# A change to a kernel

A Trainium2 kernel in raw Bass. Each change is traced through the code before it is run; then its result is given, and at the end why.

## The inputs

From the reference program:

~~~python
D_MODEL = 1024
BATCH = 1
SEQ = 512
DEPTH = 1
HEAD_DIM = 64
SWA_Q_HEADS = 8
SWA_KV_HEADS = 2
SWA_GROUP = SWA_Q_HEADS // SWA_KV_HEADS
WINDOW = 128
DIFF_HEADS = 4
DIFF_V_DIM = 2 * HEAD_DIM
SWA_WIDTH = SWA_Q_HEADS * HEAD_DIM
DIFF_WIDTH = DIFF_HEADS * DIFF_V_DIM
MIX_WIDTH = SWA_WIDTH + DIFF_WIDTH
QA_COLS = SWA_Q_HEADS * HEAD_DIM
KA_COLS = SWA_KV_HEADS * HEAD_DIM
VA_COLS = SWA_KV_HEADS * HEAD_DIM
QB_COLS = DIFF_HEADS * 2 * HEAD_DIM
KB_COLS = DIFF_HEADS * 2 * HEAD_DIM
VB_COLS = DIFF_HEADS * DIFF_V_DIM
IN_COLS = QA_COLS + KA_COLS + VA_COLS + QB_COLS + KB_COLS + VB_COLS
IN_SPLITS = (QA_COLS, QA_COLS + KA_COLS, QA_COLS + KA_COLS + VA_COLS,
             QA_COLS + KA_COLS + VA_COLS + QB_COLS,
             QA_COLS + KA_COLS + VA_COLS + QB_COLS + KB_COLS)
Q_BLOCK = 128
D_FF = 4 * D_MODEL
CONV_WIDTH = 3
EPS = 1e-6
N_HEADS = 16
ATTN_WIDTH = N_HEADS * HEAD_DIM
KV_LATENT = 128
IDX_HEADS = 8
IDX_DIM = 64
TOPK_MAX = 256
RNN_WIDTH = 1024
def setup_inputs(seed=0):
    out = dict(first_inputs(seed))
    for name, value in second_inputs(seed + 1).items():
        if name != "x":
            out[name + "_2"] = value
    return out
def setup_inputs(seed=0):
    import zlib
    import numpy as np
    out = dict(_drawn_inputs(seed))
    spreads = {}
    factors = {'diff_lq1': 8.0,
     'conv_b': 2.714,
     'norm_gain_2': 6.655,
     'b_merge_2': 37.799,
     'kv_norm_gain_2': 8.0,
     'idx_ln_gain_2': 8.0,
     'idx_ln_bias_2': 8.0,
     'conv_b_2': 24.26,
     'b_rg_a_2': 64.0,
     'b_rg_x_2': 64.0,
     'final_norm_gain_2': 31.111}
    for name, (base, spread) in spreads.items():
        noise = np.random.default_rng([zlib.crc32(name.encode()), seed]).standard_normal(out[name].shape)
        drawn = base * np.exp(spread * noise) if base else spread * noise
        out[name] = __import__('jax').numpy.asarray(drawn.astype(out[name].dtype))
    for name, factor in factors.items():
        out[name] = (out[name] * factor).astype(out[name].dtype)
    return out
~~~

## The kernel

This version passes the check below. Parts that the changes do not touch are left out, as marked.

~~~python
from contextlib import ExitStack
import concourse.bass as bass
from concourse import mybir
F32 = mybir.dt.float32
F32R = mybir.dt.float32r
I32 = mybir.dt.int32
ALU = mybir.AluOpType
ACT = mybir.ActivationFunctionType
AX_X = mybir.AxisListType.X
P = 128
S = 512
D = 1024
DC = D // P
NB = S // P
HD = 64
# ... lines 16 to 20 left out
EPS = 1e-6
# ... lines 22 to 26 left out
STAGES = [("in1", 3), ("fill1", 6), ("out1", 4), ("up0", 8), ("up1", 8), ("dn0", 4), ("up2", 8), ("dn1", 4),
          ("up3", 8), ("dn2", 4), ("dn3", 4), ("in2a", 7), ("xr", 4), ("rg", 8), ("wr", 4),
          ("ga", 4), ("mga", 4), ("ap", 4), ("out2", 4)]
FIRST, NPANELS = {}, 0
for _name, _n in STAGES:
    FIRST[_name] = (NPANELS, _n)
# ... lines 33 to 38 stand in the diff
FILL_TILES = [(6, 10), (14, 15), (7, 11), (16, 17), (8, 12), (9, 13)]
PAIR_HEADS = [(j, SWA_PAIRS + j) for j in range(SWA_PAIRS)]
COLS, NCOLS = {}, 0
for _name, _n in [("attn_pre", 8), ("swa_out", 4), ("subln", 1), ("attn_post", 8), ("ffn_pre", 8),
                  ("cw0", 64), ("cw1", 64), ("cw2", 64), ("cb", 64), ("ffn_post", 8), ("norm2", 8),
# ... lines 44 to 53 left out
def build(nc, panels, xT, cols_in, lamv_in, wi_in, rgw_in, uk_in, uv_in, outT):
    spill = nc.dram_tensor("x2_spill", (P, DC, S), F32, kind="Internal").ap()
    with ExitStack() as ctx:
        KB = 1024
        ARENA0 = 16512 + 32
        def at(name, shape, kb, dt=F32):
            size = 4
            for n in shape[1:]:
                size *= n
            assert kb * KB + size <= 207.5 * KB, (name, kb, size)
            return nc.alloc_sbuf_tensor_at(name, shape, dt, offset=ARENA0 + int(kb * KB))
        def sem(name):
            return ctx.enter_context(nc.semaphore(name))
        XT = at("XT", [P, DC, S], 0)
        XH = at("XH", [P, DC, S], 16, F32R)
        XL = at("XL", [P, DC, S], 32, F32R)
        WH = at("WH", [P, 2, DC, 256], 48, F32R)
        WL = at("WL", [P, 2, DC, 256], 64, F32R)
        RAW = at("RAW", [P, 2, DC * 256], 80)
        PROJ = at("PROJ", [P, 18, S], 96)
        VA = at("VA", [P, NB, P], 132)
        VB = at("VB", [P, DIFF_HEADS, NB, P], 134)
        MIX = at("MIX", [P, DC, S], 142)
        SQ1 = at("SQ1", [P, DC, S], 142)
        NDS = at("NDS", [P, 256], 158)
        NECF = at("NECF", [P, S], 159)
        PD = [at(f"PD{k}", [P, 2, S], 162 + 4 * k) for k in range(3)]
        PTD = at("PTD", [P, 2, NB, S], 174)
        PTW = at("PTW", [P, 2, 2, NB * 256], 174)
# ... lines 83 to 92 stand in the diff
        SQF = at("SQF", [P, DC, S], 96)
        QT = at("QT", [P, 8, S], 96)
        CKV = at("CKV", [P, 2, S], 112)
# ... lines 96 to 99 left out
        GA = at("GA", [P, 8, S], 150)
        MGA = [at(f"MGA{k}", [P, 2, S], kb) for k, kb in enumerate((4, 134, 138, 146))]
        OLO = at("OLO", [P, 8, S], 96, F32R)
        QI = at("QI", [P, 4, S], 150)
# ... lines 104 to 113 left out
        MD = at("MD", [P, 1152], 166)
# ... lines 115 to 128 left out
        SQ2 = at("SQ2", [P, DC, S], 118)
        COL = at("COL", [P, NCOLS], 196)
        EC = at("EC", [P, S], 198)
        IDN = at("IDN", [P, P], 200)
        O1024 = at("O1024", [P, P], 200.5)
# ... lines 134 to 143 stand in the diff
        SMN = [0]
        def small(n):
            SMN[0] += n
            assert SMN[0] <= 240
            return SM[:, SMN[0] - n:SMN[0]]
# ... lines 149 to 152 left out
        HALF_B = small(16)
        HALF_M = small(16)
# ... lines 155 to 161 left out
        M8 = small(24)
        WX = small(32)
        NM3 = small(6)
        DEN3 = small(6)
        RTL = small(1)
# ... lines 167 to 172 stand in the diff
        loaded_b2 = sem("loaded_b2")
        loaded_wi = sem("loaded_wi")
        spilled = sem("spilled")
# ... lines 176 to 179 left out
        w_lo = sem("w_lo")
        panel_done = sem("panel_done")
        evac = sem("evac")
        consts = sem("consts")
        act_step = sem("act_step")
        dve_step = sem("dve_step")
        named = {}
        def once(name):
            if name not in named:
                named[name] = sem(name)
            return named[name]
# ... lines 191 to 223 left out
        def _(pool):
# ... lines 225 to 234 left out
            pool.affine_select(out=EC[:], in_=dist_i, compare_op=ALU.is_ge, fill=FAR,
                               base=(NB - 1) * P, pattern=[[-1, S]], channel_multiplier=1).then_inc(consts, 1)
            pool.wait_ge(consts, 6)
            pool.affine_select(out=PD[1][:, 0, 0:256], in_=EC[:, 2 * P:], compare_op=ALU.is_ge, fill=FAR,
                               base=-1, pattern=[[1, 256]], channel_multiplier=-1).then_inc(consts, 1)
            pool.memset(O512[:], 1.0 / 512).then_inc(consts, 1)
            pool.memset(O128[:], 1.0 / 128).then_inc(consts, 1)
            for p in range(2, NPANELS):
# ... lines 243 to 246 left out
                if LO_ON_DVE[p - 1]:
                    pool.wait_ge(w_lo, p)
                for q in range(4):
                    piece = slice(512 * q, 512 * q + 512)
                    ins = pool.tensor_tensor(WL[:, s].rearrange("p a b -> p (a b)")[:, piece], RAW[:, s, piece],
                                             WH[:, s].rearrange("p a b -> p (a b)")[:, piece].bitcast(F32), ALU.subtract)
# ... lines 253 to 259 stand in the diff
                order = [(m, c) for m in range(2) for c in range(DC)]
                if ready is not None:
                    order = [(m, c) for c in range(DC) for m in range(2)]
                for m, c in order:
                    if ready is not None and m == 0:
                        pe.wait_ge(ready[0], ready[1] + c + 1)
                    ms = slice(m * P, (m + 1) * P)
                    o = PG[:, 2 * s + m, :]
# ... lines 268 to 273 stand in the diff
                if piece == 0:
                    pe.wait_ge(w_lo, p + 1)
                    pe.wait_ge(evac, p - 1)
                passes = [(m, c, w, x) for m in range(2) for c in range(DC) for w, x in ((WH, XH), (WH, XL), (WL, XH))]
                for n in range(6 * piece, 6 * piece + 6):
                    m, c, w, x = passes[n]
                    mm = pe.matmul(PG[:, 2 * s + m, :], w[:, s, c, m * P:(m + 1) * P], x[:, c, :],
# ... lines 281 to 291 stand in the diff
            def mean_square(name, parts, bank=1, warm=0):
                for k, (signal, value, tile) in enumerate(parts):
                    if warm and k == 2:
                        keep_warm(8)
                    pe.wait_ge(signal, value)
                    mm = pe.matmul(PX[:, bank, :], O1024[:], tile, start=(k == 0), stop=(k == len(parts) - 1))
                mm.then_inc(once(name + "_sum"), 1)
            def keep_warm(n):
                for _ in range(n):
                    pe.matmul(PX[:, 3, 0:P], O1024[:], O1024[:], start=True, stop=True)
            def gemm_sums(name, norm, src, xh=XH, xl=XL, ready=None):
                gemm(name, xh, xl, ready)
                acc, sq = once(norm + "_acc"), once(norm + "_sq")
                mean_square(norm, [(acc, 1, src[:, 0, :]), (acc, 1, src[:, 1, :]), (sq, 4, src[:, 6, :]), (sq, 4, src[:, 7, :])],
# ... lines 306 to 315 stand in the diff
            gemm_norm("in1", "n1", SQ1, "x1_split")
            def turn_values(t, bank):
                tile = 5 if t == 0 else 13 + t
                for b in range(NB):
                    mm = pe.transpose(PX[:, bank, b * P:(b + 1) * P], PROJ[:, tile, b * P:(b + 1) * P], IDN[:])
                mm.then_inc(once("v_turned"), 1)
            def fill_piece(n):
# ... lines 323 to 326 left out
                if piece == 0:
                    pe.wait_ge(w_lo, p + 1)
# ... lines 329 to 338 left out
                elif piece == 7:
                    mm.then_inc(panel_done, 1)
                elif n in (44, 45):
# ... lines 342 to 351 stand in the diff
                if half == 0:
                    if t % 4 == 0:
                        pe.wait_ge(w_lo, p + 1)
# ... lines 355 to 361 left out
                if half == 1:
                    mm.then_inc(panel_done if t % 4 == 3 else once("low_tile"), 1)
            def high_chunk(c, tiles):
                p = FIRST["out1"][0] + 2
                if c == 4:
                    pe.wait_ge(w_lo, p + 1)
# ... lines 368 to 420 left out
            def mix_sums(k):
                tiles = range(4) if k == 0 else [3 + k]
# ... lines 423 to 474 left out
            mix_sums(4)
            high_chunk(6, range(4))
# ... lines 477 to 500 stand in the diff
                    pe.wait_ge(once(pre + "_copied"), u)
                for m in range(maps):
# ... lines 503 to 517 stand in the diff
                    o = PX[0:8, 0, :]
                    pe.matmul(o, WIH[:, c, :], XH[:, c, :], start=(c == 0), stop=False)
                    pe.matmul(o, WIL[:, c, :], XH[:, c, :], start=False, stop=False)
                    mm = pe.matmul(o, WIH[:, c, :], XL[:, c, :], start=False, stop=(c == DC - 1))
                mm.then_inc(once("wx_ready"), 1)
            def kv_sums():
                pe.wait_ge(evac, FIRST["in2a"][0] + 1)
# ... lines 525 to 527 left out
            def ln_sums():
                pe.wait_ge(once("ln_sq"), 1)
                pe.matmul(PX[:, 2, :], O128[:], CSQ[:, 1, :], start=True, stop=True).then_inc(once("ln_sum"), 1)
            def turns():
                pe.wait_ge(once("wxt"), 1)
                pe.wait_ge(once("ln_x"), 1)
# ... lines 534 to 540 stand in the diff
                qb, j = u // IDX_HEADS + 1, u % IDX_HEADS
                n = (qb + 1) * P
                rows = slice((j % 2) * HD, (j % 2) * HD + HD)
# ... lines 544 to 548 left out
                pe.matmul(PG[:, u % 4, 0:n], ql, KIH[rows, 0:n], start=False, stop=True).then_inc(once("idx_s"), 1)
# ... lines 550 to 650 left out
        def _(act):
            step_ = Count(act_step)
# ... lines 653 to 655 left out
            def hi_ahead(p):
                act.wait_ge(panel_done, p + 1)
                if p + 2 < NPANELS:
                    hi(p + 2, p % 2, (p + 2) // 2)
            def hi_stage(name, skip=0):
                p0, n = FIRST[name]
                q0 = p0 + skip
                with act.Fori(0, (n - skip) // 2) as i:
                    for b in range(2):
                        act.wait_ge(panel_done, i * 2 + (q0 + b + 1))
# ... lines 666 to 668 left out
            def hi_squares(name, norm, dst, src):
                p0 = FIRST[name][0]
                for k in range(4):
                    hi_ahead(p0 + k)
                    if k == 3:
                        act.activation(ES[:, 0:1], EPST, ACT.Ln)
                    act.wait_ge(evac, p0 + k + 1)
# ... lines 676 to 687 stand in the diff
                        .then_inc(once(name + "_sq"), 1)
            def split(name, ready, src, cname=None, dst=XH, tiles=range(DC)):
                for c in tiles:
                    if ready is not None:
                        act.wait_ge(once(ready), c + 1)
                    if cname is None:
                        act.activation(dst[:, c, :], src[:, c, :], ACT.Copy).then_inc(once(name), 1)
                    else:
                        act.activation(dst[:, c, :], src[:, c, :], ACT.Copy, scale=col(cname, c)).then_inc(once(name), 1)
            for k in (1, 3):
                act.dma_start(XT[:, 2 * k:2 * k + 2, :], xT_chunks(k)).then_inc(loaded_x[k], 16)
# ... lines 699 to 714 left out
            def copy_values(t, bank):
                act.wait_ge(once("v_turned"), t + 1)
                dst = VA[:].rearrange("p a b -> p (a b)") if t == 0 else VB[:, t - 1].rearrange("p a b -> p (a b)")
                act.activation(dst, PX[:, bank, :], ACT.Copy).then_inc(once("v_copied"), 1)
            def att_exp(w):
# ... lines 720 to 722 left out
                for m in range(2):
                    ins = act.activation(PD[s][:, m, 0:n], PD[s][:, m, 0:n], ACT.Exp, bias=NM3[:, 2 * s + m:2 * s + m + 1],
                                         scale=-1.0, accum_out=DEN3[:, 2 * s + m:2 * s + m + 1])
# ... lines 726 to 777 left out
                    copy_values({9: 1, 10: 2, 16: 3, 17: 4}[w], 1)
            mix_hi(3)
            mix_square(4)
# ... lines 781 to 797 stand in the diff
            def up(q):
                p0 = FIRST[f"up{q}"][0]
                def conv0(c, k, b, p):
                    act.wait_ge(evac, p + 1)
                    for m in range(2):
                        ins = act.activation(C[:, b, m, :], U[:, b, m, :], ACT.Identity,
                                             bias=col("cb", k + 32 * m), scale=col("cw2", k + 32 * m))
                    ins.then_inc(once("conv0"), 1)
                def a_hi(c, n, b):
                    act.wait_ge(once("a_ready"), n)
                    act.activation(AH[:, q % 2, c, :] if isinstance(c, int) else
                                   AH[:, q % 2, bass.ds(c, 1), :].rearrange("p a n -> p (a n)"),
                                   Z[:, b, :], ACT.Copy).then_inc(once("a_hi"), 1)
                def tanh(n, b):
                    act.wait_ge(once("inner"), n)
                    act.activation(Z[:, b, :], Z[:, b, :], ACT.Tanh, scale=0.7978845608028654).then_inc(once("tanh"), 1)
                def panel(i, b, first):
                    p = i * 2 + (p0 + b)
                    c = i * 2 + b
                    n = c + 8 * q
                    act.wait_ge(panel_done, p + 1)
                    hi(None, (p0 + b) % 2, i + (p0 + b + 2) // 2)
                    conv0(c, n, b, p)
                    if not first:
                        a_hi(c - 1, n, 1 - b)
                    tanh(n + 1, b)
# ... lines 824 to 829 left out
            up(0)
            up(1)
            hi_stage("dn0")
            up(2)
# ... lines 834 to 841 stand in the diff
            act.dma_start(spill, XT[:]).then_inc(spilled, 16)
            factor("n5", R[:])
            act.wait_ge(loaded_wi, 16)
            act.activation(WIH[:], WIR[:], ACT.Copy).then_inc(once("wi_hi"), 1)
            p0 = FIRST["in2a"][0]
            for t in range(7):
                hi_ahead(p0 + t)
                if t == 1:
                    act.wait_ge(evac, p0 + 1)
                    act.activation(CSQ[:, 0, :], CKV[:, 0, :], ACT.Square).then_inc(once("kv_sq"), 1)
                if t == 2:
                    factor("kv", CSQ[:, 0, :])
                    act.wait_ge(once("ln_x"), 1)
                    act.activation(CSQ[:, 1, :], KC[:], ACT.Square).then_inc(once("ln_sq"), 1)
# ... lines 856 to 874 left out
            def conv0(t):
                if t >= 2:
                    act.wait_ge(once("rg_ix"), t - 1)
                for m in range(2):
                    act.activation(XC[:, t % 2, m, :], XR[:, 2 * t + m, :], ACT.Identity, bias=col("rb", 2 * t + m),
                                   scale=col("rw", 24 + 2 * t + m)).then_inc(once("rg_conv0"), 1)
# ... lines 881 to 890 left out
            for t in range(4):
# ... lines 892 to 902 left out
                for m in range(2):
                    ins = act.activation(i_[:, m, :], PX[:, 2 + m, :], ACT.Tanh,
                                         bias=HALF_B[:, 8 + 2 * t + m:8 + 2 * t + m + 1], scale=0.5)
# ... lines 906 to 925 left out
            for t in range(4):
                for m in range(2):
                    ins = act.activation(GA[:, 2 * t + m, :], GA[:, 2 * t + m, :], ACT.Tanh,
                                         bias=HALF_M[:, 8 + 2 * t + m:9 + 2 * t + m], scale=0.5)
# ... lines 930 to 941 left out
            def mla_exp(u):
# ... lines 943 to 945 left out
                for m in range(2):
                    ins = act.activation(PM[s][:, m, 0:n], PM[s][:, m, 0:n], ACT.Exp,
                                         bias=NM3[:, 2 * s + m:2 * s + m + 1], scale=SLOPES_2[2 * g + m],
# ... lines 949 to 993 left out
        def _(dve):
            step_ = Count(dve_step)
            def link(ins):
                step_(ins)
                dve.wait_ge(dve_step, step_.n)
# ... lines 999 to 1017 left out
            def lo(s, hi_count):
                dve.wait_ge(w_hi, hi_count)
                dve.tensor_tensor(WL[:, s].rearrange("p a b -> p (a b)"), RAW[:, s, :],
                                  WH[:, s].rearrange("p a b -> p (a b)").bitcast(F32), ALU.subtract).then_inc(w_lo, 1)
            def lo_ahead(p):
                if p + 2 < NPANELS and LO_ON_DVE[p + 2]:
                    if not LO_ON_DVE[p + 1]:
                        dve.wait_ge(w_lo, p + 2)
                    lo(p % 2, p + 3)
            def evac_sums(name, norm, sq, out):
                p0 = FIRST[name][0]
                for k in range(4):
                    dve.wait_ge(panel_done, p0 + k + 1)
                    out(k, psum_of(p0 + k), k % 2).then_inc(evac, 1)
                    lo_ahead(p0 + k)
                    if k == 2:
                        add_pairs(norm, sq, 2)
            def evac_stage(name, out, p0=None):
                p0, n = FIRST[name]
                def step(p, k, b, i):
                    dve.wait_ge(panel_done, p + 1)
                    out(k, psum_of(p0 + b), b).then_inc(evac, 1)
                    if name in LO_STAGES:
                        lo((p0 + b) % 2, p + 3)
                pairs(dve, name, step)
            def two(buf, k, off=0):
                if isinstance(k, int):
                    return buf[:, 2 * k + off:2 * k + off + 2, :]
                return buf[:, bass.ds(k * 2 + off, 2), :]
# ... lines 1047 to 1096 left out
            for k in range(3):
                dve.wait_ge(panel_done, k + 1)
                if k < 2:
                    for t in range(2):
                        ins = dve.scalar_tensor_tensor(out=PROJ[:, 2 * k + t, :], in0=PG[:, 2 * (k % 2) + t, :],
                                                       scalar=QSC[:, 2 * k + t:2 * k + t + 1], in1=R[:],
                                                       op0=ALU.mult, op1=ALU.mult)
                else:
                    ins = dve.tensor_tensor(two(PROJ, k), psum_of(k), rr(), ALU.mult)
                ins.then_inc(evac, 1)
            def att_logits(w):
# ... lines 1108 to 1115 left out
                for m in range(2):
# ... lines 1117 to 1120 left out
                    dve.tensor_tensor_reduce(out=PD[s][:, m, 0:n], in0=dist, in1=PG[:, 2 * (w % 2) + m, 0:n],
                                             scale=-slope, scalar=first, op0=ALU.add, op1=ALU.min,
                                             accum_out=NM3[:, 2 * s + m:2 * s + m + 1]).then_inc(once("att_logits"), 1)
            def att_probs(w):
# ... lines 1125 to 1132 left out
                else:
# ... lines 1134 to 1136 left out
                    ins = dve.scalar_tensor_tensor(out=PD[s][:, 0, 0:n], in0=PD[s][:, 0, 0:n], scalar=den[:, 0:1],
                                                   in1=PD[s][:, 1, 0:n], op0=ALU.mult, op1=ALU.subtract)
                ins.then_inc(once("att_probs"), 1)
            def fill1_out(k, m):
# ... lines 1141 to 1145 left out
                if 6 <= tile < 10:
                    ins = dve.scalar_tensor_tensor(out=PROJ[:, tile, :], in0=PX[:, 2, :], scalar=SCALE / SLOPES_1[2 + tile],
                                                   in1=R[:], op0=ALU.mult, op1=ALU.mult)
                else:
                    ins = dve.tensor_tensor(PROJ[:, tile, :], PX[:, 2, :], R[:], ALU.mult)
# ... lines 1151 to 1197 left out
                    mix_lo((w - 21) // NB)
            mix_scale(3)
            diff_out(3)
# ... lines 1201 to 1244 stand in the diff
                p0 = FIRST[f"up{q}"][0]
                def one(buf, c):
                    return buf[:, q % 2, c, :] if isinstance(c, int) else \
# ... lines 1248 to 1258 left out
                def panel(i, b, first):
                    p = i * 2 + (p0 + b)
                    c = i * 2 + b
                    n = c + 8 * q
                    dve.wait_ge(panel_done, p + 1)
                    dve.tensor_tensor(U[:, b], psum_of(p0 + b), rr(), ALU.mult).then_inc(evac, 1)
                    if not first:
                        a_mult(n, 1 - b)
                    lo((p0 + b) % 2, p + 3)
                    dve.wait_ge(evac, p + 1)
                    dve.wait_ge(once("conv0"), n + 1)
                    for m in range(2):
                        step_(dve.scalar_tensor_tensor(out=C[:, b, m, 1:], in0=U[:, b, m, 0:S - 1], scalar=col("cw1", n + 32 * m),
                                                       in1=C[:, b, m, 1:], op0=ALU.mult, op1=ALU.add))
                    dve.wait_ge(dve_step, step_.n)
                    for m in range(2):
                        step_(dve.scalar_tensor_tensor(out=C[:, b, m, 2:], in0=U[:, b, m, 0:S - 2], scalar=col("cw0", n + 32 * m),
                                                       in1=C[:, b, m, 2:], op0=ALU.mult, op1=ALU.add))
                    dve.wait_ge(dve_step, step_.n)
                    link(dve.scalar_tensor_tensor(out=Z[:, b, :], in0=C[:, b, 0, :], scalar=0.044715, in1=C[:, b, 0, :],
                                                  op0=ALU.mult, op1=ALU.mult))
                    dve.scalar_tensor_tensor(out=Z[:, b, :], in0=Z[:, b, :], scalar=1.0, in1=C[:, b, 0, :],
                                             op0=ALU.add, op1=ALU.mult).then_inc(once("inner"), 1)
                    if not first:
                        a_lo(c - 1, n, 1 - b)
                panel(0, 0, True)
                panel(0, 1, False)
                base, per = step_.n, 12
                with dve.Fori(1, 4) as i:
                    step_.n = i * per + (base - per)
                    panel(i, 0, False)
                    panel(i, 1, False)
                step_.n = base + 3 * per
                a_mult(8 * q + 8, 1)
# ... lines 1293 to 1306 stand in the diff
            for t in range(7):
                if t == 1:
                    dve.wait_ge(once("wi_hi"), 1)
                    dve.tensor_tensor(WIL[:], WIR[:], WIH[:].bitcast(F32), ALU.subtract).then_inc(once("wi_split"), 2)
                dve.wait_ge(panel_done, p0 + t + 1)
                dst = CKV[:] if t == 0 else two(QI, t - 1) if t < 3 else two(QT, t - 3)
                dve.tensor_tensor(dst, psum_of(p0 + t), rr(), ALU.mult).then_inc(evac, 1)
                if t == 2:
                    dve.wait_ge(once("wx_ready"), 1)
                    dve.scalar_tensor_tensor(out=WXT[0:8, :], in0=PX[0:8, 0, :], scalar=IDX_HEADS ** -0.5 * HD ** -0.5,
                                             in1=R[0:8, :], op0=ALU.mult, op1=ALU.mult).then_inc(once("wxt"), 1)
                    dve.wait_ge(once("ln_mean"), 1)
                    dve.wait_ge(evac, p0 + 1)
                    dve.scalar_tensor_tensor(out=KC[:], in0=PX[:, 3, :], scalar=-1.0, in1=CKV[:, 1, :],
                                             op0=ALU.mult, op1=ALU.add).then_inc(once("ln_x"), 1)
# ... lines 1322 to 1340 left out
            OFF = {1: 0, 2: 256, 3: 640}
            for u in range(24):
                qb, j = u // 8 + 1, u % 8
                n = (qb + 1) * P
                acc = MD[:, OFF[qb]:OFF[qb] + n]
# ... lines 1346 to 1362 left out
            def rg_conv(t):
                xc = XC[:, t % 2]
                dve.wait_ge(once("rg_conv0"), 2 * t + 2)
                for d in (1, 2, 3):
                    for m in range(2):
                        ins = dve.scalar_tensor_tensor(out=xc[:, m, d:], in0=XR[:, 2 * t + m, 0:S - d],
# ... lines 1369 to 1462 left out
            def mla_logits(u):
# ... lines 1464 to 1470 left out
                for m in range(2):
                    dve.tensor_tensor_reduce(out=PM[s][:, m, 0:n], in0=dist, in1=PG[:, 2 * (u % 2) + m, 0:n],
                                             scale=1.0, scalar=-3e38, op0=ALU.add, op1=ALU.max,
                                             accum_out=MX3[:, 2 * s + m:2 * s + m + 1]).then_inc(once("mla_logits"), 1)
# ... lines 1475 to 1539 left out
def kernel(**inputs):
# ... lines 1541 to 1545 left out
    def panel(w):
        n = w.shape[1] // 256
        return w.reshape(8, 128, n, 256).transpose(2, 1, 0, 3).reshape(n, 128, 2048)
# ... lines 1549 to 1554 left out
    def quarters(w):
        return np.stack([w[512 * k:512 * k + 512, 512 * n:512 * n + 512].reshape(4, 128, 512).transpose(1, 0, 2).reshape(128, 2048)
                         for k in range(2) for n in range(2)])
    up = a["w_up"].reshape(1024, 2, 32, 128).transpose(0, 2, 1, 3).reshape(1024, 8192)
    w2 = a["w_in_2"]
    off = np.cumsum([0, 1024, 128, 512, 64, 8, 1024, 1024, 1024, 2048])
    q2, ckv, qi, ki, wi, ga, xr, gr, mg = (w2[:, off[i]:off[i + 1]] for i in range(9))
# ... lines 1562 to 1568 stand in the diff
        panel(np.concatenate([ckv, ki, ki], 1)), panel(qi), panel(q2), panel(xr), inter(gr, mg[:, 1024:]), panel(a["w_rnn_proj_2"]),
        panel(ga), panel(mg[:, :1024]), panel(a["w_attn_proj_2"]), panel(a["w_out_2"]),
    ], 0)
# ... lines 1572 to 1575 left out
    col = np.concatenate([
# ... lines 1577 to 1601 left out
~~~

## The check

Each version is built for the chip and then run in the instruction-level simulator with its race detector on. The run must end, and the outputs must be finite and agree with the reference within bounds. A version can fail by a data race, a semaphore race, a deadlock, NaN or inf, wrong values, a read of memory that it has not written, or a refusal by the build. The simulator fills memory that was never written with NaN and refuses most reads of bytes that still belong to an earlier tile.

## Change 1, to the kernel above

~~~diff
--- before.py
+++ after.py
@@ -33,6 +33,7 @@
     NPANELS += _n
 LO_STAGES = ("up0", "up1", "dn0", "up2", "dn1", "up3", "dn2", "dn3", "rg")
 LO_ON_DVE = [True] * 2 + [False] * (NPANELS - 2)
+LO_ON_DVE[FIRST["in2a"][0]] = LO_ON_DVE[FIRST["in2a"][0] + 1] = True
 for _name in LO_STAGES:
     for _p in range(FIRST[_name][0], FIRST[_name][0] + FIRST[_name][1]):
         LO_ON_DVE[_p] = True
@@ -83,10 +84,11 @@
         MR = at("MR", [P, S], 194)
         MSQ = at("MSQ", [P, DC, S], 96)
         Y1 = at("Y1", [P, DC, S], 142)
+        Y4 = at("Y4", [P, NB, 2 * S], 162)
         SQY = at("SQY", [P, DC, S], 96)
         AH = at("AH", [P, 2, DC, S], 96, F32R)
         AL = at("AL", [P, 2, DC, S], 128, F32R)
-        FA = at("FA", [P, DC, S], 160)
+        F4 = at("F4", [P, NB, 2 * S], 160)
         U = at("U", [P, 2, 2, S], 176)
         C = at("C", [P, 2, 2, S], 184)
         Z = at("Z", [P, 2, S], 192)
@@ -134,10 +136,16 @@
         O512 = at("O512", [P, P], 203)
         O128 = at("O128", [P, P], 203.5)
         R = at("R", [P, S], 201)
+        DG = at("DG", [P, 2, P], 180)
         LV = at("LV", [P, 4, HD], 205)
         SM = at("SM", [P, 240], 206)
         PG = ctx.enter_context(nc.psum_tensor("PG", [P, 4, S], F32))
         PX = ctx.enter_context(nc.psum_tensor("PX", [P, 4, S], F32))
+        BANKS = {"n2": [PX[:, 1, :], PX[:, 0, :], PX[:, 2, :], PG[:, 1, :], PX[:, 3, :], PG[:, 0, :]],
+                 "n4": [PX[:, 0, :], PX[:, 1, :], PX[:, 2, :], PX[:, 3, :], PG[:, 0, :], PG[:, 1, :]]}
+        for banks in BANKS.values():
+            banks += banks[:2]
+        TURN = {"n2": 0, "n4": 1}
         def col(name, k, n=1):
             return COL[:, COLS[name] + k:COLS[name] + k + n] if isinstance(k, int) else \
                 COL[:, bass.ds(k + COLS[name], n)]
@@ -167,6 +175,11 @@
         KSC = small(8)
         NSL = small(MLA_HEADS)
         WORD = small(1)
+        SSA = small(NB)
+        SSB = small(NB)
+        MSV = small(NB)
+        MSR = small(NB)
+        RTK = small(3 * NB)
         loaded_x = [sem(f"loaded_x{k}") for k in range(4)]
         loaded_lam = sem("loaded_lam")
         loaded_c = sem("loaded_c")
@@ -253,7 +266,7 @@
                 ins.then_inc(w_lo, 1)
         @block.tensor
         def _(pe):
-            def one_panel(p, s, xh=XH, xl=XL, ready=None):
+            def one_panel(p, s, xh=XH, xl=XL, ready=None, chunk_done=None):
                 pe.wait_ge(w_lo, p + 1)
                 if not (isinstance(p, int) and p < 2):
                     pe.wait_ge(evac, p - 1)
@@ -268,6 +281,8 @@
                     pe.matmul(o, WH[:, s, c, ms], xh[:, c, :], start=(c == 0), stop=False)
                     pe.matmul(o, WH[:, s, c, ms], xl[:, c, :], start=False, stop=False)
                     mm = pe.matmul(o, WL[:, s, c, ms], xh[:, c, :], start=False, stop=(c == DC - 1))
+                    if chunk_done is not None and m == 1 and c < 2:
+                        chunk_done(c)
                 mm.then_inc(panel_done, 1)
             def panel_piece(p, piece):
                 s = p % 2
@@ -281,11 +296,11 @@
                                    start=(n % 24 == 0), stop=(n % 24 == 23))
                 if piece == 7:
                     mm.then_inc(panel_done, 1)
-            def gemm(name, xh=XH, xl=XL, ready=None, after={}):
+            def gemm(name, xh=XH, xl=XL, ready=None, after={}, chunk_done=None):
                 p0, _ = FIRST[name]
                 peeled = 1 + max([-1, *after, 0 if ready else -1, 1 if p0 == 0 else -1])
                 for k in range(peeled):
-                    one_panel(p0 + k, (p0 + k) % 2, xh, xl, ready if k == 0 else None)
+                    one_panel(p0 + k, (p0 + k) % 2, xh, xl, ready if k == 0 else None, chunk_done if k == 0 else None)
                     if k in after:
                         after[k]()
                 pairs(pe, name, lambda p, k, b, i: one_panel(p, (p0 + peeled + b) % 2, xh, xl), peeled)
@@ -306,10 +321,57 @@
                             warm=1)
                 if name != "out2":
                     keep_warm(30)
-            def gemm_norm(name, norm, src, ready, more={}):
+            def gemm_norm(name, norm, src, ready, more={}, chunk_done=None):
                 acc = once(norm + "_acc")
                 gemm(name, ready=(once(ready), 0),
-                     after={0: lambda: mean_square(norm, [(acc, 1, src[:, 0, :]), (acc, 1, src[:, 1, :])]), **more})
+                     after={0: lambda: mean_square(norm, [(acc, 1, src[:, 0, :]), (acc, 1, src[:, 1, :])]), **more},
+                     chunk_done=chunk_done)
+            def down_panel(q, k):
+                p = FIRST[f"dn{q}"][0] + k
+                f, half = divmod(k, 2)
+                pe.wait_ge(w_lo, p + 1)
+                if half == 0:
+                    pe.wait_ge(evac, p - 2)
+                for t in range(NB):
+                    o = PG[:, (t + 2) % NB, :] if f else PX[:, t, :]
+                    ts = slice(t * P, (t + 1) * P)
+                    for c in range(4):
+                        wh, wl = (w[:, p % 2].rearrange("p a b -> p (a b)")[:, c * S:(c + 1) * S] for w in (WH, WL))
+                        ah, al = (a[:, q % 2, 4 * half + c, ts] for a in (AH, AL))
+                        pe.matmul(o, ah, wh, start=(half == 0 and c == 0), stop=False)
+                        pe.matmul(o, al, wh, start=False, stop=False)
+                        mm = pe.matmul(o, ah, wl, start=False, stop=(half == 1 and c == 3))
+                    if half == 1 and t < NB - 1:
+                        mm.then_inc(once("dn_tile"), 1)
+                mm.then_inc(panel_done, 1)
+            def turn_back(norm, y, c, tiles):
+                for t in tiles:
+                    o = BANKS[norm][c][:, t * P:(t + 1) * P]
+                    src = y[:, t, c * P:(c + 1) * P]
+                    if t < 2:
+                        mm = pe.transpose(o, src, IDN[:])
+                    else:
+                        mm = pe.matmul(o, src, DG[:, t - 2, :], start=True, stop=True)
+                if NB - 1 in tiles:
+                    mm.then_inc(once("tok_turned"), 1)
+            def turn_all(norm, y, last_out):
+                pe.wait_ge(once("tok_scaled"), 2 * TURN[norm] + 2)
+                for c in range(4):
+                    turn_back(norm, y, c, (0, 1))
+                pe.wait_ge(once("tok_factor"), 4 * TURN[norm] + 3)
+                for c in range(4):
+                    turn_back(norm, y, c, (2,))
+                turn_back(norm, y, 4, (0, 1, 2))
+                last_out()
+                turn_back(norm, y, 5, (0, 1, 2))
+                pe.wait_ge(once("tok_factor"), 4 * TURN[norm] + 4)
+                for c in range(6):
+                    turn_back(norm, y, c, (3,))
+            def turn_rest(norm, y, new):
+                def chunk_done(c):
+                    pe.wait_ge(once(new), c + 1)
+                    turn_back(norm, y, 6 + c, range(NB))
+                return chunk_done
             pe.wait_ge(consts, 3)
             pe.wait_ge(raw_in[0], 16)
             keep_warm(14)
@@ -342,10 +404,11 @@
                     mm.then_inc(once("x1_free"), 1)
             def out_pass(o, p, t, c, c0, xh_first=False):
                 s = p % 2
-                wh, wl = (w[:, s].rearrange("p a b -> p (a b)")[:, (c - c0) * S + t * P:(c - c0) * S + t * P + P] for w in (WH, WL))
-                pe.matmul(o, wh, XH[:, c, :], start=(c == c0), stop=False)
-                pe.matmul(o, wh, XL[:, c, :], start=False, stop=False)
-                return pe.matmul(o, wl, XH[:, c, :], start=False, stop=(c == c0 + 3))
+                wh, wl = (w[:, s].rearrange("p a b -> p (a b)")[:, (c - c0) * S:(c - c0 + 1) * S] for w in (WH, WL))
+                xh, xl = (x[:, c, t * P:(t + 1) * P] for x in (XH, XL))
+                pe.matmul(o, xh, wh, start=(c == c0), stop=False)
+                pe.matmul(o, xl, wh, start=False, stop=False)
+                return pe.matmul(o, xh, wl, start=False, stop=(c == c0 + 3))
             def low_piece(n):
                 t, half = divmod(n, 2)
                 p = FIRST["out1"][0] + t // 4
@@ -477,24 +540,16 @@
             high_chunk(7, range(4)).then_inc(panel_done, 1)
             p = FIRST["out1"][0] + 3
             pe.wait_ge(w_lo, p + 1)
-            acc, sq = once("n2_acc"), once("n2_sq")
-            for t in range(4):
+            for t in range(NB):
                 if t == 1:
                     pe.wait_ge(evac, p - 1)
                 if t == 3:
                     pe.wait_ge(evac, p)
-                    pe.wait_ge(acc, 1)
-                    pe.matmul(PX[:, 1, :], O1024[:], SQY[:, 0, :], start=True, stop=False)
-                    pe.matmul(PX[:, 1, :], O1024[:], SQY[:, 1, :], start=False, stop=False)
                 o = PX[:, (0, 2, 3)[t], :] if t < 3 else PG[:, 0, :]
                 for c in range(4, DC):
                     mm = out_pass(o, p, t, c, 4)
                 mm.then_inc(once("y1_tile") if t < 3 else panel_done, 1)
-            for t in range(2):
-                pe.wait_ge(sq, 4 + t)
-                mm = pe.matmul(PX[:, 1, :], O1024[:], SQY[:, 6 + t, :], start=False, stop=(t == 1))
-            mm.then_inc(once("n2_sum"), 1)
-            keep_warm(30)
+            turn_all("n2", Y4, lambda: pe.wait_ge(evac, FIRST["out1"][0] + 4))
             def unit_turn(pre, src, u, qb, maps):
                 pe.wait_ge(once(pre + "_probs"), u + 1)
                 if u >= 1:
@@ -503,15 +558,15 @@
                     for kb in range(qb + 1):
                         mm = pe.transpose(PX[:, m, kb * P:(kb + 1) * P], src[u % 3][:, m, kb * P:(kb + 1) * P], IDN[:])
                 mm.then_inc(once(pre + "_turned"), 1)
-            gemm_norm("up0", "n3", SQY, "x2_split")
+            gemm_norm("up0", "n3", SQY, "x2_split", chunk_done=turn_rest("n2", Y4, "x2_new"))
             gemm("up1")
             for q, nxt in enumerate(["up2", "up3", None, None]):
                 pe.wait_ge(once("a_lo"), 8 * (q + 1))
-                if q < 3:
-                    gemm(f"dn{q}", AH[:, q % 2], AL[:, q % 2])
+                for k in range(4):
+                    down_panel(q, k)
                 if nxt:
                     gemm(nxt)
-            gemm_sums("dn3", "n4", SQF, AH[:, 1], AL[:, 1])
+            turn_all("n4", F4, lambda: pe.wait_ge(evac, FIRST["dn3"][0] + 4))
             def w_idx():
                 pe.wait_ge(once("wi_split"), 2)
                 for c in range(DC):
@@ -534,7 +589,8 @@
                 for b in range(NB):
                     mm = pe.transpose(PX[:, 3, b * 8:(b + 1) * 8], WXT[0:8, b * P:(b + 1) * P], IDN[0:8, 0:8])
                 mm.then_inc(once("wx_turned"), 1)
-            gemm_norm("in2a", "n5", SQF, "x3_split", {1: w_idx, 2: kv_sums, 3: ln_sums, 4: turns})
+            gemm_norm("in2a", "n5", SQF, "x3_split", {1: w_idx, 2: kv_sums, 3: ln_sums, 4: turns},
+                      turn_rest("n4", F4, "x3_new"))
             pe.wait_ge(once("idx_split"), 2)
             pe.wait_ge(evac, FIRST["xr"][0])
             for u in range(3 * IDX_HEADS):
@@ -676,12 +732,32 @@
                     act.activation(dst[:, 2 * k:2 * k + 2, :], src[:, 2 * k:2 * k + 2, :], ACT.Square)\
                         .then_inc(once(norm + "_sq"), 1)
             def factor(name, dst, bank=1, count=1):
-                if name not in ("n2", "n4", "n6"):
+                if name != "n6":
                     act.preload_act_table_set("natural_log")
                 act.wait_ge(once(name + "_sum"), count)
                 step_(act.activation(dst, PX[:, bank, :], ACT.Ln, bias=EPST))
                 act.wait_ge(act_step, step_.n)
                 act.activation(dst, dst, ACT.Exp, scale=-0.5).then_inc(once(name + "_r"), 1)
+            def half_squares(norm, y, t, f, dump):
+                act.activation(dump[:, 4 * f + t, :], y[:, t, f * S:(f + 1) * S], ACT.Square,
+                               accum_out=(SSB if f else SSA)[:, t:t + 1]).then_inc(once("tok_sum"), 1)
+            def token_factors(norm, y, last_out, dump, ahead):
+                for t in range(NB):
+                    if t < 3:
+                        act.wait_ge(once("tok_y"), 3 * TURN[norm] + t + 1)
+                    else:
+                        act.wait_ge(*last_out)
+                    half_squares(norm, y, t, 1, dump)
+                    if t == 0:
+                        act.wait_ge(once("tok_half"), TURN[norm] + 1)
+                    act.wait_ge(once("tok_sum"), 8 * TURN[norm] + 5 + t)
+                    act.activation(MSR[:, t:t + 1], SSB[:, t:t + 1], ACT.Sqrt, bias=MSV[:, t:t + 1], scale=1.0 / 1024)\
+                        .then_inc(once("tok_root"), 1)
+                    if t < 2:
+                        act.wait_ge(once("tok_factor"), 4 * TURN[norm] + t + 1)
+                        act.activation(y[:, t, :], y[:, t, :], ACT.Copy, scale=RTK[:, 3 * t + 2:3 * t + 3])\
+                            .then_inc(once("tok_scaled"), 1)
+                hi_ahead(ahead)
             def squares(name, dst, src):
                 for k in range(4):
                     act.activation(dst[:, 2 * k:2 * k + 2, :], src[:, 2 * k:2 * k + 2, :], ACT.Square)\
@@ -781,17 +857,12 @@
             factor("mix", MR[:], 1, 5)
             mix_hi(4)
             hi_ahead(FIRST["out1"][0] + 2)
-            sq = once("n2_sq")
-            for k, (signal, value) in enumerate([(once("y1_out"), 1), (evac, FIRST["out1"][0] + 3), (once("y1_out"), 3)]):
-                act.wait_ge(signal, value)
-                act.activation(SQY[:, 2 * k:2 * k + 2, :], Y1[:, 2 * k:2 * k + 2, :], ACT.Square).then_inc(sq, 1)
-            act.preload_act_table_set("natural_log")
-            act.wait_ge(once("y1_out"), 4)
-            act.activation(SQY[:, 6, :], Y1[:, 6, :], ACT.Square).then_inc(sq, 1)
-            act.wait_ge(evac, FIRST["out1"][0] + 4)
-            act.activation(SQY[:, 7, :], Y1[:, 7, :], ACT.Square).then_inc(sq, 1)
-            hi_ahead(FIRST["out1"][0] + 3)
-            factor("n2", R[:])
+            act.preload_act_table_set("sqrt_and_others")
+            for t in range(NB):
+                if t % 2 == 0:
+                    act.wait_ge(*((once("y1_out"), 1) if t == 0 else (evac, FIRST["out1"][0] + 3)))
+                half_squares("n2", Y4, t, 0, SQY)
+            token_factors("n2", Y4, (evac, FIRST["out1"][0] + 4), SQY, FIRST["out1"][0] + 3)
             split("x2_hi", "x2_new", XT, "ffn_pre")
             squares("n3", SQY, XT)
             factor("n3", R[:])
@@ -834,8 +905,16 @@
             hi_stage("dn1")
             up(3)
             hi_stage("dn2")
-            hi_squares("dn3", "n4", SQF, FA)
-            factor("n4", R[:])
+            p0 = FIRST["dn3"][0]
+            act.preload_act_table_set("sqrt_and_others")
+            for k in range(2):
+                hi_ahead(p0 + k)
+            for t in range(NB):
+                if t % 2 == 0:
+                    act.wait_ge(*((once("f_out"), 1) if t == 0 else (evac, p0 + 2)))
+                half_squares("n4", F4, t, 0, SQF)
+            hi_ahead(p0 + 2)
+            token_factors("n4", F4, (evac, p0 + 4), SQF, p0 + 3)
             split("x3_hi", "x3_new", XT, "norm2")
             act.dma_start(WIR[:], wi_in).then_inc(loaded_wi, 16)
             squares("n5", SQF, XT)
@@ -1201,44 +1280,51 @@
             mix_lo(3)
             mix_scale(4)
             mix_lo(4)
+            def first_half(norm):
+                dve.wait_ge(once("tok_sum"), 8 * TURN[norm] + NB)
+                dve.tensor_scalar(MSV, SSA, 1.0 / 1024, EPS, ALU.mult, ALU.add).then_inc(once("tok_half"), 1)
+            def token_factor(norm, t):
+                v, r = MSV[:, t:t + 1], [RTK[:, 3 * t + k:3 * t + k + 1] for k in range(3)]
+                dve.wait_ge(once("tok_root"), 4 * TURN[norm] + t + 1)
+                link(dve.reciprocal(r[0], MSR[:, t:t + 1]))
+                link(dve.scalar_tensor_tensor(out=v, in0=SSB[:, t:t + 1], scalar=1.0 / 1024, in1=v,
+                                              op0=ALU.mult, op1=ALU.add))
+                link(dve.scalar_tensor_tensor(out=r[1], in0=r[0], scalar=v, in1=r[0], op0=ALU.mult, op1=ALU.mult))
+                link(dve.tensor_scalar(r[1], r[1], -0.5, 1.5, ALU.mult, ALU.add))
+                if t < 2:
+                    dve.tensor_tensor(r[2], r[0], r[1], ALU.mult).then_inc(once("tok_factor"), 1)
+                else:
+                    dve.tensor_scalar(DG[:, t - 2, :], IDN[:], r[0], r[1], ALU.mult, ALU.mult).then_inc(once("tok_factor"), 1)
             p = FIRST["out1"][0] + 2
             dve.wait_ge(panel_done, p + 1)
             for k in range(2):
-                dve.tensor_tensor(two(Y1, k), PG[:, 2 * k:2 * k + 2, :], two(Y1, k), ALU.add)\
+                dve.tensor_tensor(Y4[:, 2 * k:2 * k + 2, 0:S], PG[:, 2 * k:2 * k + 2, :], two(Y1, k), ALU.add)\
                     .then_inc(evac if k else once("y1_out"), 1)
-            lo_ahead(p)
-            for t in range(4):
+            for t in range(NB):
                 if t < 3:
                     dve.wait_ge(once("y1_tile"), t + 1)
                 else:
                     dve.wait_ge(panel_done, p + 2)
-                dve.tensor_tensor(Y1[:, 4 + t, :], PX[:, (0, 2, 3)[t], :] if t < 3 else PG[:, 0, :], PROJ[:, 14 + t, :], ALU.add)\
-                    .then_inc(once("y1_out") if t < 3 else evac, 1)
-                if t < 2:
-                    dve.wait_ge(once("n2_sq"), t + 2)
-                    ins = dve.tensor_tensor(SQY[:, 0:2, :], SQY[:, 0:2, :], SQY[:, 2 * t + 2:2 * t + 4, :], ALU.add)
-                    if t == 0:
-                        link(ins)
-                    else:
-                        ins.then_inc(once("n2_acc"), 1)
-            lo_ahead(p + 1)
-            def post(name, y, cname, new, hi_name, lo_name, gain):
-                dve.wait_ge(once(name + "_r"), 1)
-                base = step_.n
-                for c in range(DC + 3):
+                dve.tensor_tensor(Y4[:, t, S:], PX[:, (0, 2, 3)[t], :] if t < 3 else PG[:, 0, :], PROJ[:, 14 + t, :], ALU.add)\
+                    .then_inc(once("tok_y") if t < 3 else evac, 1)
+                if t == 0:
+                    first_half("n2")
+                    lo_ahead(p)
+                token_factor("n2", t)
+            def post(norm, cname, new, hi_name, lo_name, gain, ahead):
+                for c in range(DC + 1):
                     if c < DC:
-                        step_(dve.scalar_tensor_tensor(out=y[:, c, :], in0=y[:, c, :], scalar=col(cname, c),
-                                                       in1=R[:], op0=ALU.mult, op1=ALU.mult))
-                    if 1 <= c <= DC:
-                        dve.wait_ge(dve_step, base + c)
-                        dve.tensor_tensor(XT[:, c - 1, :], XT[:, c - 1, :], y[:, c - 1, :], ALU.add).then_inc(once(new), 1)
-                    if c >= 3:
-                        k = c - 3
+                        dve.wait_ge(once("tok_turned"), 8 * TURN[norm] + c + 1)
+                        dve.scalar_tensor_tensor(out=XT[:, c, :], in0=BANKS[norm][c], scalar=col(cname, c),
+                                                 in1=XT[:, c, :], op0=ALU.mult, op1=ALU.add).then_inc(once(new), 1)
+                    if c >= 1:
+                        k = c - 1
                         dve.wait_ge(once(hi_name), k + 1)
                         dve.scalar_tensor_tensor(out=XL[:, k, :], in0=XT[:, k, :], scalar=col(gain, k),
                                                  in1=XH[:, k, :].bitcast(F32), op0=ALU.mult, op1=ALU.subtract)\
                             .then_inc(once(lo_name), 1)
-            post("n2", Y1, "attn_post", "x2_new", "x2_hi", "x2_split", "ffn_pre")
+                lo_ahead(ahead)
+            post("n2", "attn_post", "x2_new", "x2_hi", "x2_split", "ffn_pre", FIRST["out1"][0] + 3)
             add_pairs("n3", SQY, 3)
             dve.wait_ge(once("n3_r"), 1)
             def up(q):
@@ -1293,14 +1379,55 @@
                 a_lo(7, 8 * q + 8, 1)
             up(0)
             up(1)
-            evac_stage("dn0", lambda k, ps, b: dve.tensor_scalar(two(FA, k), ps, 1.0, None, ALU.mult))
-            add_f = lambda k, ps, b: dve.tensor_tensor(two(FA, k), ps, two(FA, k), ALU.add)
+            def down_out(q):
+                p0 = FIRST[f"dn{q}"][0]
+                for k in range(4):
+                    f, half = divmod(k, 2)
+                    if half == 1:
+                        for m in range(2):
+                            if m == 0:
+                                dve.wait_ge(once("dn_tile"), 6 * q + 3 * f + 2)
+                            else:
+                                dve.wait_ge(panel_done, p0 + k + 1)
+                            src = PG[:, 2 - 2 * m:4 - 2 * m, :] if f else PX[:, 2 * m:2 * m + 2, :]
+                            dst = F4[:, 2 * m:2 * m + 2, f * S:(f + 1) * S]
+                            if q == 0:
+                                ins = dve.tensor_scalar(dst, src, 1.0, None, ALU.mult)
+                            else:
+                                ins = dve.tensor_tensor(dst, src, dst, ALU.add)
+                            ins.then_inc(evac, 1)
+                    lo((p0 + k) % 2, p0 + k + 3)
+            def down_last():
+                p0 = FIRST["dn3"][0]
+                for k in range(2):
+                    if k == 1:
+                        for m in range(2):
+                            if m == 0:
+                                dve.wait_ge(once("dn_tile"), 20)
+                            else:
+                                dve.wait_ge(panel_done, p0 + 2)
+                            dst = F4[:, 2 * m:2 * m + 2, 0:S]
+                            dve.tensor_tensor(dst, PX[:, 2 * m:2 * m + 2, :], dst, ALU.add)\
+                                .then_inc(evac if m else once("f_out"), 1 + m)
+                    lo((p0 + k) % 2, p0 + k + 3)
+                for t in range(NB):
+                    if t < 3:
+                        dve.wait_ge(once("dn_tile"), 22 + t)
+                    else:
+                        dve.wait_ge(panel_done, p0 + 4)
+                    dst = F4[:, t, S:]
+                    dve.tensor_tensor(dst, PG[:, (t + 2) % NB, :], dst, ALU.add).then_inc(once("tok_y") if t < 3 else evac, 1 + t // 3)
+                    if t == 0:
+                        first_half("n4")
+                        lo_ahead(p0 + 2)
+                    token_factor("n4", t)
+            down_out(0)
             up(2)
-            evac_stage("dn1", add_f)
+            down_out(1)
             up(3)
-            evac_stage("dn2", add_f)
-            evac_sums("dn3", "n4", SQF, add_f)
-            post("n4", FA, "ffn_post", "x3_new", "x3_hi", "x3_split", "norm2")
+            down_out(2)
+            down_last()
+            post("n4", "ffn_post", "x3_new", "x3_hi", "x3_split", "norm2", FIRST["dn3"][0] + 3)
             add_pairs("n5", SQF, 3)
             dve.wait_ge(once("n5_r"), 1)
             p0 = FIRST["in2a"][0]
@@ -1562,7 +1689,9 @@
     def inter(x, y):
         x, y = panel(x), panel(y)
         return np.stack([x, y], 1).reshape(2 * x.shape[0], 128, 2048)
-    ups, downs = panel(up), [panel(a["w_down"][1024 * q:1024 * (q + 1)]) for q in range(4)]
+    def halves(w):
+        return quarters(w)[[0, 2, 1, 3]]
+    ups, downs = panel(up), [halves(a["w_down"][1024 * q:1024 * (q + 1)]) for q in range(4)]
     panels = np.concatenate([
         panel(w_in), quarters(w_out), ups[0:8], ups[8:16], downs[0], ups[16:24], downs[1], ups[24:32],
         downs[2], downs[3],
~~~

### Trace

1. The hunks, in order.
- `LO_ON_DVE` becomes True for the first two in2a panels.
- `Y4` (162 to 178 KB), `F4` (160 to 176) and `DG` (180 to 181) are placed; `FA` goes.
- `BANKS` and `TURN` are added.
- 28 more `small` columns are taken.
- `one_panel`, `gemm` and `gemm_norm` get `chunk_done`.
- `down_panel`, `turn_back`, `turn_all` and `turn_rest` are new on PE.
- `out_pass` swaps stationary and moving operands.
- The n2 and n4 sums on PE are replaced by turns.
- ACT gets `half_squares` and `token_factors`.
- DVE gets `first_half`, `token_factor`, `down_out`, `down_last` and a new `post`.
- The host reorders w_down by `halves`.

2. Panel numbers from `STAGES`: out1 9–12, up0 13–20, up1 21–28, dn0 29–32, up2 33–40, dn1 41–44, up3 45–52, dn2 53–56, dn3 57–60, in2a 61–67.

3. Layout. `quarters` gives (row half, column half) as 00, 01, 10, 11. Index `[0, 2, 1, 3]` gives 00, 10, 01, 11. `down_panel` takes `f, half = divmod(k, 2)` and `AH` chunk `4*half + c`, so k=1 is rows 512–1023, columns 0–511. That agrees. In `out_pass`, `xh.T @ wh` gives tokens by 512 features, one bank. The high half adds `two(Y1, k)` for columns 0–511 and `PROJ[:, 14+t]` for 512–1023. The low-half evacuation is left out, but its tile indices fit this reading.

4. down_panel counts. `dn_tile` rises 3 per f, so f=0 of q=3 ends tile 1 at 18+2=20 and f=1 tile 0 at 22, as waited. Evac in dn0: f=0 adds two (31), f=1 adds two (33). Does up2 overwrite PG too early? Panel 33 (s=1, PG2–3) waits evac 32, which the m=0 read of `PG[2:4]` supplies. Panel 34 (PG0–1) waits 33, supplied by m=1. Closed exactly.
At k=2 PE waits `evac` p0, so all up panels have left PG. For PX in dn3, panel 57 waits evac 55, meaning both f=0 evacuations of dn2 are complete; this also orders the DVE re-read of `F4`'s first half. Panel 59 waits 57, ordering the second half.

5. Weight pipeline in dn. DVE at k=0 calls `lo(p0%2, p0+3)`, needing ACT's hi after `panel_done` p0+1. PE's k=2 needs that lo, and k=3 needs the one after the k=1 evacuation, which needs only panel k=1. No cycle. In dn3 ACT does `hi_ahead(57)`, `(58)`, four first-half squares, then `hi_ahead(59)`; DVE's `first_half` needs only the squares, and `lo_ahead(59)` needs the hi of panel 61. Panel 59 on PE needs evac 57 and w_lo 60, both earlier.

6. `w_lo` with two incrementers. DVE's `lo_ahead(11)` finds panel 12 off DVE and waits `w_lo` 13 before adding. Panels 13–62 are all DVE's. Pool's panel 63 has `if LO_ON_DVE[p - 1]`, so it waits 63. The hand-overs are ordered, provided the unprinted loop lines skip panels by the same table.

7. Token factors. `tok_sum` is 4 after the first halves and 5+t after each second, matching `8*TURN+5+t`. `first_half` forms SSA/1024+EPS; the root adds SSB/1024. DVE overwrites `v` only after `tok_root`, after ACT has read it. ACT read `MSV` only after `tok_half`. Inside `token_factor`, each DVE read of what its own earlier instructions wrote is behind `link`, as the Trainium skill's VectorE page demands, since its DRAIN does not protect a read after write; its read of `first_half`'s `MSV` is ordered through `tok_half` and `tok_root`. The step is r0·(1.5−0.5·v·r0²), one Newton step; `DG` holds the same product on the diagonal.
Cycle? DVE t=0 waits root 1; ACT has waited `tok_y` 1 and `tok_half` 1, both given earlier by DVE. ACT then waits factor 1. They alternate and finish.

8. Turn banks, n2. y1 tiles sit in PX0, PX2, PX3, PG0. `tok_scaled` 2 implies t=0 and t=1 were read, freeing PX0 and PX2; PG1 is free by evac 12; PX1 was last read by the mix factor, earlier on ACT with a completion wait. `tok_factor` 3 frees PX3 for chunk 4. `last_out` waits evac 13, freeing PG0 for chunk 5.
n4: PX was read at f=0. PG0 is read at t=2, before factor 7. PG1 at t=3, before evac 61. Good.
A bank pair across engines: the skill's PSUM page says two engines on one bank and quadrant collide. DVE reads bank c only after `tok_turned` c+1, incremented by the last tile of that chunk; chunks 6 and 7 reuse banks 0 and 1 after `new` 1 and 2, the very reads that freed them.

9. Do the interleaved turns collide with the GEMM? Panels 13 and 61 have s=1, so PG2–3; the turns then use PX only. Panel 14 takes PG0–1 while DVE may still read chunks 3 and 5 there: its evac wait does not cover those reads. Panel 13's c=7 waits split 8, and DVE issues split 8 after all eight bank reads. Closed; the same holds for n3 and n5 sums in PX1.
Progress: split 1 needs `tok_turned` 2 and ACT's hi 1, which waits `new` 1, and `chunk_done(0)` needs split 1 and `new` 1; chunk 1 similarly. No cycle.

10. Memory overlays. `Y4` covers PD and the start of PTD; it is written after panel 11, which follows every attention read on PE. `Y4`'s tail (176–178) lies under `U[:,0]`, and `DG` under `U[:,1]`; U is written after panels 13 and 14, beyond the last turn. In n4, `DG` is written after up3 consumed U. `SQF` (96–112) is `AH[:,0]`, last read in dn2, before `f_out`. Later buffers over `F4`, such as the `WIR` load, follow x3_new 8 and thus the last turn.

11. Build. DG is 1 KB, everything else lies under the limit. The `small` sum cannot be formed, since several calls are left out; an assert guards it at 240. Visible columns plus 28 leave ample apparent room. The table-set name `sqrt_and_others` is one the skill lists. GpSimd touches none of the new PSUM uses.

12. Transposition values. `src.T` lands at columns t*P; t<2 are scaled in place by ACT before the turn, t≥2 through `DG`, so every token is scaled once. `post` multiplies by the per-feature column and adds XT. Consistent.

13. Weighing. No fault survives. The riskiest new access is panel 14 writing PG0–1 under the `post` reads, closed by the `ready` wait for split 8. Residual doubt is the unprinted `small` total and loop lines. The forecast is a pass.

Verdict before the run: it passes the check (chance of passing: 82 in 100).

### Result

The version passed the check. It also gave the right result on a Trainium2 chip.

## Why change 1 passed

A near version failed with a data race:

~~~text
PsumBankConflict: PSUM bank conflict (core 0): PE WRITE(PX) and the earlier DVE READ(PX) both use PSUM bank 7, partitions 0-31, and nothing orders them: the earlier instruction is DVE instruction #414 and engine PE is only synchronized with DVE instructions through #413.
Prior Instruction I-7733 : DVE TensorTensor wait:S[y1_tile]>=3 out=[dt.float32@Y4_70_set+2560:[[4096, 128], [1, 512]]] in=[dt.float32@PX_set+1536:[[2048, 128], [1, 512]], dt.float32@PROJ_55_set+8192:[[9216, 128], [1, 512]]] op=AluOpType.add  update:S[tok_y]++1
[cut]
~~~

From that version to this one:

~~~diff
--- before.py
+++ after.py
@@ -142,5 +142,5 @@
         PG = ctx.enter_context(nc.psum_tensor("PG", [P, 4, S], F32))
         PX = ctx.enter_context(nc.psum_tensor("PX", [P, 4, S], F32))
-        BANKS = {"n2": [PX[:, 1, :], PX[:, 0, :], PX[:, 2, :], PX[:, 3, :], PG[:, 1, :], PG[:, 0, :]],
+        BANKS = {"n2": [PX[:, 1, :], PX[:, 0, :], PX[:, 2, :], PG[:, 1, :], PX[:, 3, :], PG[:, 0, :]],
                  "n4": [PX[:, 0, :], PX[:, 1, :], PX[:, 2, :], PX[:, 3, :], PG[:, 0, :], PG[:, 1, :]]}
         for banks in BANKS.values():
@@ -357,9 +357,10 @@
             def turn_all(norm, y, last_out):
                 pe.wait_ge(once("tok_scaled"), 2 * TURN[norm] + 2)
-                for c in range(5):
+                for c in range(4):
                     turn_back(norm, y, c, (0, 1))
                 pe.wait_ge(once("tok_factor"), 4 * TURN[norm] + 3)
-                for c in range(5):
+                for c in range(4):
                     turn_back(norm, y, c, (2,))
+                turn_back(norm, y, 4, (0, 1, 2))
                 last_out()
                 turn_back(norm, y, 5, (0, 1, 2))
~~~

The easiest place to break is `turn_all`, which begins writing turned chunks into PSUM banks while `y1` tiles are still waiting in them. Its first wait, `tok_scaled` 2, rests on `tok_factor` 2, so it covers only the DVE reads of tiles 0 and 1, in PX0 and PX2. Tile 2 lies in `PX[:, 3, :]` and DVE reads it afterwards.

The version keeps that bank for chunk 4, and `turn_back(norm, y, 4, (0, 1, 2))` comes after the wait for `tok_factor` 3. That wait covers the read: read, `tok_y` 3, ACT's squares and `tok_root` 3, then `tok_factor` 3. Chunk 3 takes PG1, already freed by evac 12.

The near version listed PX3 as chunk 3 and ran `for c in range(5)` before that wait. Its message names the DVE add with `y1_tile` >= 3, `PX_set+1536` (bank 3 of PX, PSUM bank 7), and PE synchronized only through #413. Both edits are needed: either alone leaves PX3 among the early chunks. In n4 the old loop would also have written PG0 with no wait that covers tile 2's read (not run).

The rule, from the message and the Trainium skill's PSUM page: two engines on one bank and quadrant must be ordered.

The trace in hindsight. The forecast was right. Step 8 decided it: it matched each chunk's bank with the read that frees it, including "`tok_factor` 3 frees PX3 for chunk 4" and, for n4, PG0 before factor 7. That is the exact spot where the near version failed, although step 13 ranked panel 14's write of PG0–1 as riskier. Step 6 rested on the unprinted Pool loop lines, step 11 on an unprinted `small` total, and step 10 on left-out placements such as `WIR`; step 3 leaned on the left-out low-half evacuation. The passing check settles these for this build and for the simulator, and the chip run gave the right result.

To carry over. When a change reuses PSUM banks for transposes while another engine is still draining matmul tiles from them, list for each bank the last read and check that the wait before the first new write descends from that read. A wait that covers only the earlier tiles does not protect a later tile's bank.
